# A change to a kernel

A Trainium2 kernel in Tile. Each change is traced through the code before it is run; then its result is given, and at the end why.

## The inputs

From the reference program:

~~~python
D_MODEL = 1024
BATCH = 1
SEQ = 1024
DEPTH = 1
D_MIX = 2 * D_MODEL
D_A = D_MIX // 2
D_B = D_MIX - D_A
A_GROUPS = 8
A_GROUP_DIM = D_A // A_GROUPS
A_CHUNK = 128
B_HEADS = 4
B_DK = D_B // 2 // B_HEADS
B_DV = D_B // B_HEADS
B_GATE_RANK = 16
B_GATE_TAU = 16.0
B_CHUNK = 64
D_IN = 3 * D_A + 2 * B_HEADS * B_DK + 2 * D_B + B_GATE_RANK
EPS = 1e-6
_first_inputs = first_inputs
_narrow_inputs = first_inputs
D_PLE = 256
M_HEADS = 4
M_HEAD_DIM = 128
M_WIDTH = M_HEADS * M_HEAD_DIM
M_CONV = 5
M_CHUNK = 64
N_GATE = 4 * M_HEADS
A_HEADS = 8
A_KV_HEADS = 2
A_HEAD_DIM = 64
A_WIDTH = A_HEADS * A_HEAD_DIM
A_KV_WIDTH = A_KV_HEADS * A_HEAD_DIM
A_GROUP = A_HEADS // A_KV_HEADS
WINDOW = 128
A_BLOCK = 128
MIX_WIDTH = M_WIDTH + A_WIDTH
IN_WIDTH = 4 * M_WIDTH + N_GATE + A_WIDTH + 2 * A_KV_WIDTH
D_FF = ((-(-8 * D_MODEL // 3) + 255) // 256) * 256
ALPHA = (2 * DEPTH) ** 0.25
BETA = (8 * DEPTH) ** -0.25
LN_EPS = 1e-5
MH_EPS = 1e-6
_first_inputs_2 = second_inputs
def setup_inputs(seed=0):
    out = dict(first_inputs(seed))
    for name, value in second_inputs(seed + 1).items():
        if name != "x":
            out[name + "_2"] = value
    for name, value in third_inputs(seed + 2).items():
        if name != "x":
            out[name + "_3"] = value
    return out
def setup_inputs(seed=0):
    import zlib
    import numpy as np
    out = dict(_drawn_inputs(seed))
    spreads = {}
    factors = {}
    for name, (base, spread) in spreads.items():
        noise = np.random.default_rng([zlib.crc32(name.encode()), seed]).standard_normal(out[name].shape)
        drawn = base * np.exp(spread * noise) if base else spread * noise
        out[name] = __import__('jax').numpy.asarray(drawn.astype(out[name].dtype))
    for name, factor in factors.items():
        out[name] = (out[name] * factor).astype(out[name].dtype)
    return out
~~~

## The kernel

This version passes the check below. Parts that the changes do not touch are left out, as marked.

~~~python
import math
from contextlib import ExitStack
import numpy as np
import concourse.bass as bass
import concourse.tile as tile
from concourse import mybir
from concourse.masks import make_identity
F32 = mybir.dt.float32
F32R = mybir.dt.float32r
U32 = mybir.dt.uint32
AF = mybir.ActivationFunctionType
ALU = mybir.AluOpType
AX = mybir.AxisListType
PSUM = bass.MemoryType.PSUM
DRAM = bass.MemoryType.DRAM
S = 1024
D = 1024
P = 128
NT = S // P
KT = D // P
# ... lines 21 to 24 left out
class Core:
    def __init__(self, ctx, tc):
# ... lines 27 to 35 left out
        self.ps_tr = ctx.enter_context(tc.tile_pool(name="ps_tr", bufs=2, space=PSUM))
        self.ps_mx = ctx.enter_context(tc.tile_pool(name="ps_mx", bufs=3, space=PSUM))
        self.ps_pv = ctx.enter_context(tc.tile_pool(name="ps_pv", bufs=1, space=PSUM))
        self.dram = ctx.enter_context(tc.tile_pool(name="scratch", bufs=1, space=DRAM))
# ... lines 40 to 46 left out
    def piece(self, src, n=512, kp=KP, scale=None, pool=None):
# ... lines 48 to 51 left out
        if scale is None:
            nc.scalar.copy(w[:, 1], raw)
# ... lines 54 to 69 left out
    def new_T(self, T=None):
        halves = 2 if T is None else 1
        T = ([], []) if T is None else T
        for _ in range(halves):
# ... lines 74 to 76 left out
    def put_T(self, T, m, src, k0=0, kt=KT):
        nc = self.nc
        hi, lo = T[0][m // 4], T[1][m // 4]
        cs = slice((m % 4) * P, (m % 4) * P + P)
        for j in range(0, kt, 4):
            nk = min(4, kt - j)
            pt = self.ps_tr.tile([P, 4, P], F32, name="pt", tag="tr")
# ... lines 84 to 86 left out
    def part(self, hi, lo, src):
        self.nc.scalar.copy(hi, src)
        self.nc.vector.tensor_sub(lo, src, hi.bitcast(F32))
    def tm_steps(self, T, W, m, ps, c0, n, ks=None, start=True, stop=True, every=3):
        nc = self.nc
        hi, lo = T[0][m // 4], T[1][m // 4]
        cs = slice((m % 4) * P, (m % 4) * P + P)
# ... lines 94 to 128 left out
    def bc_row(self, pool, src, n=D, tag=None, bufs=None):
        t = pool.tile([P, n], F32, name="bc", tag=tag, **({} if bufs is None else {"bufs": bufs}))
        self.nc.sync.dma_start(t, src.to_broadcast([P, n]))
        return t
# ... lines 133 to 144 left out
def chain(*gens):
    for g in gens:
        yield from g
def after(ready, gen):
    while not ready():
        yield 0.0, 2.0
    yield from gen
class Stream:
    def __init__(self, gen, total):
        self.gen, self.total, self.spent, self.ready, self.over = gen, total, 0.0, 0.0, False
        self.base = self.past = 0.0
        self.goal = total
    def far(self):
        return self.base + (1.0 - self.base) * (self.spent - self.past) / self.goal
    def step(self, t, others):
        r = next(self.gen, StopIteration)
        if r is StopIteration:
            self.over = True
            return t
        if r[0] and not self.spent:
            self.base = min([s.far() for s in others if s.spent], default=0.0)
            self.base = min(max(self.base, 0.0), 0.99)
        self.spent += r[0]
        self.ready = t + r[0] + r[1]
        return t + r[0]
def weave(*streams, back=()):
    every = [*streams, *(s for s, _ in back)]
    for s in streams:
        s.goal, s.past, s.base = s.total - s.past, s.spent, 0.0
    for s, share in back:
        s.goal, s.past, s.base = max(share, 0.1), s.spent, 0.0
    for s in every:
        s.ready = 0.0
    t = 0.0
    while any(not s.over for s in streams):
        live = [s for s in every if not s.over]
        ready = [s for s in live if s.ready <= t] or [min(live, key=lambda s: s.ready)]
        s = min(ready, key=Stream.far)
        t = s.step(max(t, s.ready), [x for x in live if x is not s])
def ln_rows(c, x, sums, g, b, junk, eps=1e-5, sums2=None, fast=False):
# ... lines 185 to 187 left out
    if sums.shape[-1] == 2:
        nc.vector.tensor_scalar(nm, sums[:, 0:1], sums[:, 1:2], -1.0 / D, op0=ALU.add, op1=ALU.mult)
    else:
        nc.vector.tensor_scalar_mul(nm, sums, -1.0 / D)
    nc.scalar.activation(junk, x, AF.Square, bias=nm, accum_out=rs)
    nc.vector.tensor_scalar(rs, rs, 1.0 / D, eps, op0=ALU.mult, op1=ALU.add)
# ... lines 194 to 201 left out
def rows_of(c, w, ks, scale):
    out = []
    for x in range(0, len(ks), 2):
        k = ks[x:x + 2]
        at = slice(k[0], k[-1] + 1, max(k[-1] - k[0], 1))
# ... lines 207 to 209 left out
def out_early(c, w, scale, T, mix, runs, x, y, tile_x, tile_y, turned=()):
# ... lines 211 to 218 left out
    for m in range(NT):
        xt = tile_x(m, len(ks) * P)
        f = 0
        for a, b in runs:
            nc.sync.dma_start(xt[:, f:f + (b - a) * P], mix[m][:, a * P:b * P])
# ... lines 224 to 230 left out
    for j in range(2):
        W = rows_of(c, w[j], ks, scale)
        for m in range(NT):
            t = tile_y(m)
            cs = slice(j * 512, (j + 1) * 512)
            nc.sync.dma_start(t, x[m][:, cs])
            ps = c.mm_ps()
            yield from c.tm_steps(T, W, m, ps, 0, 512, ks=ks)
# ... lines 239 to 241 left out
def out_late(c, w, scale, T, ks, y, g, b, acc, T4, junk):
    nc = c.nc
    W = [rows_of(c, w[j], ks, scale) for j in range(2)]
    for m in range(NT):
        nc.sync.dma_start(acc[m], y[m])
        sm = c.small.tile([P, 2], F32, name="sm", tag="ss")
        for j in range(2):
            ps = c.mm_ps()
            yield from c.tm_steps(T, W[j], m, ps, 0, 512, ks=ks)
            a = acc[m][:, j * 512:(j + 1) * 512]
            nc.vector.scalar_tensor_tensor(a, a, 1.0, ps, op0=ALU.mult, op1=ALU.add, accum_out=sm[:, j:j + 1])
        ln_rows(c, acc[m], sm, g, b, junk)
        c.put_T(T4, m, acc[m])
        yield PASS * len(ks), 0.0
def block1(c, i, x1_out):
    nc, tc = c.nc, c.tc
    EPS = 1e-6
    cols, rows = i["cols"], i["rows"]
    with ExitStack() as ctx:
        pc = ctx.enter_context(tc.tile_pool(reuse_waits="tile", name="b1c", bufs=1))
        a_scr = c.dram.tile([NT, P, D], F32, name="a_scr", tag="a_scr")
        b_scr = c.dram.tile([NT, P, D], F32, name="b_scr", tag="b_scr")
        y_scr = c.dram.tile([NT, P, D], F32, name="y1", tag="y1")
        lr = pc.tile([16, S], F32, name="lr")
        with ExitStack() as actx:
            pa = actx.enter_context(tc.tile_pool(reuse_waits="tile", name="b1a", bufs=1))
            av = [pa.tile([P, D], F32, name=f"av{m}", tag=f"av{m}") for m in range(NT)]
            with ExitStack() as sctx:
                ps_ = sctx.enter_context(tc.tile_pool(reuse_waits="tile", name="b1p", bufs=2, side="right"))
                def load(m):
                    xt = ps_.tile([P, D], F32, name="xt", tag="xt", bufs=3)
# ... lines 273 to 275 left out
                preb = c.bc_row(ps_, rows["pre"], tag="pre", bufs=1)
                W = []
                T = c.new_T()
                for m in range(NT):
# ... lines 280 to 283 left out
                    jk = ps_.tile([P, D], F32, name="xs", tag="xs")
                    ss = c.small.tile([P, 1], F32, name="ss", tag="ss")
                    nc.scalar.activation(jk, xs[m], AF.Square, accum_out=ss)
                    nc.vector.tensor_scalar(ss, ss, 1.0 / D, EPS, op0=ALU.mult, op1=ALU.add)
# ... lines 288 to 301 left out
            agb = c.bc_row(pa, rows["a_ln_g"], tag="agb")
            abb = c.bc_row(pa, rows["a_ln_b"], tag="abb")
# ... lines 304 to 311 left out
            for half in range(2):
                ps = c.mm_ps(16)
                c.fm(T, W, half, ps, 0, 16)
                nc.scalar.copy(lr[:, half * 512:(half + 1) * 512], ps)
            nc.gpsimd.affine_select(wraw, wraw, pattern=[[0, 8], [-1, P]], compare_op=ALU.is_ge,
                                    fill=0.0, base=0, channel_multiplier=1)
            for g in range(0, 8, 4):
                pt = c.ps_tr.tile([P, 4, P], F32, name="pt", tag="tr")
                for j in range(4):
                    nc.tensor.transpose(pt[:, j], wraw[:, g + j], c.idn)
                nc.scalar.copy(wsT[:, g:g + 4], pt)
            for m in range(NT):
                st = c.small.tile([P, 2], F32, name="st", tag="st")
                c.ln_stats(av[m], D, st, eps=EPS)
# ... lines 326 to 355 left out
        with ExitStack() as gctx:
            pg = gctx.enter_context(tc.tile_pool(reuse_waits="tile", name="b1g", bufs=2))
# ... lines 358 to 371 left out
            def gates(h):
                t1 = pg.tile([P, S], F32, name="t1", tag="t1", bufs=1)
                t2 = pg.tile([P, S], F32, name="t2", tag="t2", bufs=1)
                for half in range(2):
                    ps = c.mx_ps()
                    sl = slice(half * 512, (half + 1) * 512)
# ... lines 378 to 397 left out
            def project(h, e1, e2, al):
# ... lines 399 to 403 left out
                for half in range(2):
                    sl = slice(half * 512, (half + 1) * 512)
                    tl = slice(half * 4, half * 4 + 4)
                    ps = c.mm_ps()
                    yield from c.fm_steps(T, W, half, ps, 0, P)
# ... lines 409 to 413 left out
                    yield from c.fm_steps(T, W, half, ps, P, P)
# ... lines 415 to 420 left out
            def values(h, W):
                v = pg.tile([P, NT, 256], F32, name="v", tag="v")
                for m in range(NT):
                    ps = c.mm_ps(n=256)
                    yield from c.tm_steps(T, W, m, ps, 256, 256)
                    nc.scalar.copy(v[:, m], ps)
                    yield PASS, 0.0
                return v
            def attend(h, q, qo, k0, ke, v, al):
# ... lines 430 to 439 left out
                for p in range(NT):
                    ts = slice(p * P, (p + 1) * P)
                    t1 = slice(p * P + 64, (p + 1) * P)
# ... lines 443 to 445 left out
                    kt = c.ps_tr.tile([P, 4, P], F32, name="pt", tag="tr")
# ... lines 447 to 451 left out
                    if p < NT - 1:
                        kz = pg.tile([P, P], F32, name="kz", tag="kt")
                        nc.scalar.copy(kz, kt[:, 0])
# ... lines 455 to 479 left out
            def gate_of(h):
                W = c.slab(i["w_bg"][h], n=256, kp=4)
                o = pg.tile([P, NT, 256], F32, name="o", tag="o")
                for m in range(NT):
                    ps = c.mm_ps(n=256)
                    yield from c.tm_steps(T, W, m, ps, 0, 256)
# ... lines 486 to 490 left out
            def heads():
                e = gates(0)
                for h in range(4):
                    if h == 3:
                        yield from gate_of(h)
                    q = yield from project(h, *e)
                    al, e = e[2], gates(h + 1) if h < 3 else None
                    v = yield from values(h, q[4])
                    if h < 3:
                        yield from gate_of(h)
                    ready[h] = (*q[:4], v, al)
            def attends():
                for h in range(4):
                    while h not in ready:
                        yield 0.0, 2.0
                    yield from attend(h, *ready[h])
                gate.clear()
            def part(m):
                xt = pg.tile([P, D], F32, name="xt", tag="q")
                nc.sync.dma_start(xt, b_scr[m])
                c.put_T(Tb, m, xt)
            def first_half():
                nonlocal Tb
                while len(ready) < 4:
                    yield 0.0, 2.0
                Ta = c.new_T()
                for m in range(NT):
                    xt = pg.tile([P, D], F32, name="xt", tag="q")
# ... lines 519 to 521 left out
                for j in range(2):
                    W = c.slab(i["w_out"][j])
                    for m in range(NT):
                        if j and m >= 4:
                            while gate:
# ... lines 527 to 530 left out
                        yield from c.tm_steps(Ta, W, m, ps, 0, 512)
                        y = pg.tile([P, 512], F32, name="y", tag="ke")
                        nc.scalar.copy(y, ps)
                        nc.sync.dma_start(y_scr[m][:, j * 512:(j + 1) * 512], y)
# ... lines 535 to 540 left out
            weave(Stream(heads(), 246), Stream(attends(), 90), Stream(first_half(), 90))
        with ExitStack() as octx:
            po_ = octx.enter_context(tc.tile_pool(reuse_waits="tile", name="b1o", bufs=1, side="right"))
            acc = [po_.tile([P, D], F32, name=f"acc{m}", tag=f"acc{m}") for m in range(NT)]
            postb = c.bc_row(po_, rows["post"], tag="postb")
            def norm(m):
                xt = po_.tile([P, D], F32, name="xt", tag="xt", bufs=2)
                nc.sync.dma_start(xt, i["x"][m])
                jk = po_.tile([P, D], F32, name="xs", tag="xs", bufs=2)
                ss = c.small.tile([P, 1], F32, name="ss", tag="ss")
                nc.scalar.activation(jk, acc[m], AF.Square, accum_out=ss)
                nc.vector.tensor_scalar(ss, ss, 1.0 / D, EPS, op0=ALU.mult, op1=ALU.add)
                c.rsqrt(ss, 1)
                nc.vector.scalar_tensor_tensor(acc[m], acc[m], ss, postb, op0=ALU.mult, op1=ALU.mult)
                nc.vector.tensor_add(acc[m], acc[m], xt)
                nc.sync.dma_start(x1_out[m], acc[m])
            for j in range(2):
                W = c.slab(i["w_out"][j], k0=8, k1=16, scale=bng)
                for m in range(NT):
                    if j == 0:
                        nc.sync.dma_start(acc[m], y_scr[m])
                    if j and m == 4:
                        T2 = c.new_T(([], []))
                    for x in {4: (0, 1), 5: (2,), 6: (3,)}.get(m, ()) if j else ():
                        c.put_T(T2, x, acc[x])
                    ps = c.mm_ps()
                    c.tm(Tb, W, m, ps, 0, 512)
                    a = acc[m][:, j * 512:(j + 1) * 512]
                    nc.vector.tensor_add(a, a, ps)
                    if j:
                        norm(m)
            c.new_T(T2)
            for m in range(4, NT):
# ... lines 574 to 580 stand in the diff
        self.c, self.i, self.T = c, i, T
        nc = c.nc
        cols = i["cols"]
        self.convw = pc.tile([P, 5, 8], F32, name="convw")
        nc.sync.dma_start(self.convw, cols["conv_w_2"])
        self.convb = pc.tile([P, 8], F32, name="convb")
        nc.sync.dma_start(self.convb, cols["conv_b_2"])
        for t in (self.convw.rearrange("p a b -> p (a b)"), self.convb):
            nc.vector.tensor_scalar_mul(t, t, 0.5)
        self.bg = pc.tile([P, 1], F32, name="bg")
        nc.sync.dma_start(self.bg, cols["b_gate_2"])
        self.ca, self.cwi, self.cem, self.cwa = (pc.tile([P, NT, 8], F32, name=n) for n in ("ca", "cwi", "cem", "cwa"))
        self.dec = pc.tile([P, 8, NT], F32, name="dec")
        self.m_scr = c.dram.tile([8, S], F32, name="m_scr", tag="m_scr")
        self.d_scr = c.dram.tile([8, NT], F32, name="d_scr", tag="d_scr")
        self.projected, self.done = {}, {}
    def gates(self, pr):
# ... lines 598 to 606 left out
        for half in range(2):
            ps = c.mm_ps()
            yield from c.fm_steps(self.T, W, half, ps, 0, P)
# ... lines 610 to 653 left out
        for src, dst in ((gi, self.ca), (gf, self.cwa), (rs, self.cwi), (b, self.cem)):
# ... lines 655 to 658 left out
            pt = c.ps_tr.tile([P, NT, 36], F32, name="pt", tag="tr")
# ... lines 660 to 674 left out
    def project(self, h):
# ... lines 676 to 678 left out
        for j in range(2):
            raw = self.raws[j]
            for half in range(2):
                ps = c.mm_ps()
                yield from c.fm_steps(self.T, W, half, ps, j * P, P)
                nc.scalar.copy(raw[:, 2 + half * 512:514 + half * 512], ps)
# ... lines 685 to 697 left out
        for m in range(NT):
            ps = c.mm_ps(n=256)
            yield from c.tm_steps(self.T, W, m, ps, 256, 256)
# ... lines 701 to 704 left out
    def mix(self, h, mix_scr):
# ... lines 706 to 718 left out
        while h not in self.projected:
# ... lines 720 to 722 left out
        hh = pg.tile([P, NT, P], F32, name="hh", tag="hh")
        seen = set()
        def chunk(n):
            ts = slice(n * P, (n + 1) * P)
            ps = c.mx_ps()
            nc.tensor.matmul(ps[:, :P], k[:, ts], q[:, ts], start=True, stop=True)
            pt = c.ps_tr.tile([P, 4, P], F32, name="pt", tag="tr")
# ... lines 730 to 733 left out
            nc.scalar.copy(kT[:, n], pt[:, 0])
        def step(d, n, C):
            r = 4 * d + h
            first = n == (0 if d == 0 else NT - 1)
# ... lines 738 to 744 left out
            if not first:
                nc.tensor.matmul(ps[:, 129:258], q[:, n * P:(n + 1) * P], C, start=True, stop=True)
            Cn = None
            if not last:
                Cn = pg.tile([P, 129], F32, name="C", tag="C", bufs=4)
                if first:
# ... lines 751 to 755 left out
            if first:
                nc.scalar.copy(cb, ps[:, 0:129])
# ... lines 758 to 765 left out
            if n in seen:
                nc.vector.scalar_tensor_tensor(hh[:, n], cb[:, :P], rd, hh[:, n], op0=ALU.mult, op1=ALU.add)
            else:
                nc.vector.tensor_scalar(hh[:, n], cb[:, :P], rd, None, op0=ALU.mult)
# ... lines 770 to 786 left out
        for n in range(NT):
            bn = c.small.tile([P, 6], F32, name="bn1", tag="bn1")
            nc.vector.bn_stats(bn, hh[:, n])
# ... lines 790 to 793 left out
        for n in range(NT):
            nc.vector.tensor_scalar(hh[:, n], hh[:, n], st[:, n, 0:1], rs[:, n:n + 1],
                                    op0=ALU.subtract, op1=ALU.mult)
        nc.vector.scalar_tensor_tensor(hh, to, 1.0, hh, op0=ALU.add, op1=ALU.mult)
        if h < 3:
            nc.sync.dma_start(mix_scr[:, :, h * P:(h + 1) * P].rearrange("m p n -> p m n"), hh)
        self.done[h] = hh
HALF = (slice(0, 64), slice(64, P))
class Window:
    def __init__(self, c, i, T, pool):
# ... lines 804 to 813 left out
        nc.sync.dma_start(self.sink, i["rows"]["attn_sink"].to_broadcast([P, 8]))
        nc.vector.tensor_scalar_mul(self.sink[:, 4:8], self.sink[:, 4:8], 16.0)
        self.projected, self.done, self.ready = set(), set(), False
    def kv(self):
# ... lines 818 to 821 left out
        for half in range(2):
            hs = slice(half * 512, (half + 1) * 512)
            vT = pool.tile([P, 512], F32, name="ao", tag="ao")
            for c0 in (P, 0):
                ps = c.mm_ps()
                yield from c.fm_steps(self.T, W, half, ps, c0, P)
                if c0:
                    nc.scalar.copy(vT, ps)
# ... lines 830 to 834 left out
            pt = c.ps_tr.tile([P, 4, P], F32, name="pt", tag="tr")
# ... lines 836 to 840 left out
    def stream(self, p, att_scr):
# ... lines 842 to 845 left out
        def queries(g):
            ts = slice(g % 2 * 256, g % 2 * 256 + 256)
            ps = c.mx_ps()[:, :256]
            yield from c.fm_steps([[t[g // 2][:, :, ts]] for t in self.T], W, 0, ps, 0, P)
# ... lines 850 to 860 left out
        yield from queries(0)
        yield from queries(1)
# ... lines 863 to 867 left out
        def scores(x):
# ... lines 869 to 871 left out
            b0, b1 = span(n)
            nk, j0 = (b1 - b0) * P, (b0 - n + 1) * P
            ps = c.mx_ps()
            qs, ks = slice(n % 2 * P, n % 2 * P + P), slice(b0 * P, b1 * P)
# ... lines 876 to 887 left out
        def turn(x, s):
            b0, b1 = span(x // 2)
            pt = c.ps_tr.tile([P, 4, P], F32, name="pt", tag="tr")
            for y in range(b1 - b0):
                nc.tensor.transpose(pt[:, y], s[:, y * P:(y + 1) * P], c.idn)
            pT = pool.tile([P, 3, P], F32, name="apT", tag="apT", bufs=2)
            nc.scalar.copy(pT[:, :b1 - b0], pt[:, :b1 - b0])
            return pT
        def weigh(n, pTs):
            b0, b1 = span(n)
# ... lines 898 to 900 left out
            for y in range(b1 - b0):
                for e in (1, 0):
                    me = slice(64 * e, 64 * e + 64)
                    nc.tensor.matmul(pv[me, n % 4], v[:, b0 + y, me], pTs[e][:, y], start=y == 0, stop=y == b1 - b0 - 1)
            if n % 4 == 3:
                o = pool.tile([P, 512], F32, name="ao", tag="ao")
                nc.scalar.copy(o, pv.rearrange("p a b -> p (a b)"))
                nc.sync.dma_start(att_scr[p][:, (n - 3) * P:(n + 1) * P], o)
        A, pTs = None, []
        for x in range(2 * NT + 2):
# ... lines 911 to 917 left out
            if x in (3, 7):
                yield from queries(x // 4 + 2)
        self.done.add(p)
def block2(c, i, T, x1_scr, x3_scr):
    nc, tc = c.nc, c.tc
    cols, rows = i["cols"], i["rows"]
    mix_scr = c.dram.tile([NT, P, D], F32, name="mix_scr", tag="mix_scr")
    att_scr = c.dram.tile([4, P, S], F32, name="att_scr", tag="att_scr")
    y_scr = c.dram.tile([NT, P, D], F32, name="y2", tag="y2")
    e_scr = c.dram.tile([NT, P, D], F32, name="e2", tag="e2")
    def ple(pool):
        T = ([], [])
        for half in range(2):
            raw = pool.tile([P, 2, 512], F32, name="praw", tag="e", bufs=2)
            nc.sync.dma_start(raw, i["pT_2"][:, :, half * 512:(half + 1) * 512])
            for t, n in zip(T, ("ph", "pl")):
                t.append(pool.tile([P, 2, 512], F32R, name=n, tag=f"{n}{half}"))
            c.part(T[0][half], T[1][half], raw)
        W = [c.slab(i["w2_ple_proj"][j], k0=0, k1=2) for j in range(2)]
        for m in range(NT):
            e = pool.tile([P, D], F32, name="e", tag="e", bufs=2)
            for j in range(2):
                ps = c.mx_ps()
                yield from c.tm_steps(T, W[j], m, ps, 0, 512)
                nc.scalar.copy(e[:, j * 512:(j + 1) * 512], ps)
                yield 2 * PASS, 0.0
            nc.sync.dma_start(e_scr[m], e)
    def pool(stack, name, side="left", bufs=1):
        return stack.enter_context(tc.tile_pool(reuse_waits="tile", name=name, bufs=bufs, side=side))
    with ExitStack() as ctx:
        mng = pool(ctx, "m_n").tile([P, 8], F32, name="mng")
# ... lines 949 to 962 stand in the diff
            heads = Stream(after(lambda: win.ready, chain(*(win.stream(p, att_scr) for p in range(4)))), 130)
            with ExitStack() as rctx:
                weave(Stream(lstm.gates(pool(rctx, "m_r", "right")), 12), Stream(win.kv(), 22), back=[(heads, 20)])
            c.pool_lo = True
            pg = pool(mctx, "m_g", "right")
            lstm.setup(pg)
            def out_gated():
                nonlocal T3
                while not (len(win.projected) == 4 and len(lstm.projected) == 4
                           and {0, 1, 2} <= lstm.done.keys() and len(win.done) == 4):
                    yield 0.0, 2.0
                T3 = c.new_T()
                yield from out_early(c, i["w2_out"], mng, T3, mix_scr, ((0, 3),), x1_scr, y_scr,
                                     lambda m, n: pg.tile([P, n], F32, name="xt", tag=f"raw{m % 2}"),
# ... lines 977 to 983 stand in the diff
                    nc.tensor.transpose(pt[:, x], lstm.done[3][:, 4 * half + x], c.idn)
                c.part(T3[0][half][:, 3], T3[1][half][:, 3], pt.rearrange("p a b -> p (a b)"))
        c.pool_lo = False
# ... lines 987 to 999 stand in the diff
                W = c.slab(i["w2_ffn_in"][g])
                hid = ([], [])
                for half in range(2):
                    hh = pf.tile([P, 2, 512], F32R, name="hh", tag=f"hh{half}")
                    hl = pf.tile([P, 2, 512], F32R, name="hl", tag=f"hl{half}")
                    for f in range(2):
                        pg = c.any_ps()
                        c.fm(T4, W, half, pg, f * P, P)
                        sg = pf.tile([P, 512], F32, name="sg", tag="sg")
                        nc.scalar.activation(sg, pg, AF.Silu)
                        pu = c.any_ps()
                        c.fm(T4, W, half, pu, 256 + f * P, P)
                        nc.vector.tensor_mul(sg, sg, pu)
                        nc.scalar.copy(hh[:, f], sg)
                        nc.vector.tensor_sub(hl[:, f], sg, hh[:, f].bitcast(F32))
                    hid[0].append(hh)
                    hid[1].append(hl)
                return hid
            def down(g, hid):
                W = [c.slab(i["w2_ffn_out"][j], k0=2 * g, k1=2 * g + 2) for j in range(2)]
                for m in range(NT):
                    for j in range(2):
                        ps = c.any_ps()
                        c.tm(hid, W[j], m, ps, 0, 512)
                        a = acc[m][:, j * 512:(j + 1) * 512]
# ... lines 1025 to 1033 left out
        with ExitStack() as lctx:
            pl = lctx.enter_context(tc.tile_pool(reuse_waits="tile", name="b2l", bufs=1))
# ... lines 1036 to 1038 left out
            for m in range(NT):
                if m == 4:
                    T5 = c.new_T(([], []))
                for x in {4: (0, 1), 5: (2,), 6: (3,)}.get(m, ()):
                    c.put_T(T5, x, acc[x])
                sm = c.small.tile([P, 2], F32, name="sm", tag="ss")
                for j in range(2):
                    cs = slice(j * 512, (j + 1) * 512)
# ... lines 1047 to 1049 left out
                    c.tm(T4, W[j], m, ps, 0, 512)
                    tg = pl.tile([P, 512], F32, name="tg", tag="tg", bufs=2)
                    nc.scalar.activation(tg, ps, AF.Tanh, scale=0.5)
                    nc.vector.scalar_tensor_tensor(tg, tg, 1.0, e, op0=ALU.add, op1=ALU.mult)
                    a = acc[m][:, cs]
                    nc.vector.scalar_tensor_tensor(a, tg, 0.5, a, op0=ALU.mult, op1=ALU.add,
                                                   accum_out=sm[:, j:j + 1])
                if m == 0:
                    rb = {r: c.bc_row(pl, rows[r], tag=r) for r in ("ln2_g_2", "ln2_b_2", "ln_in_g_3", "ln_in_b_3")}
                    junk = pl.tile([P, D], F32, name="junk")
                s2 = c.small.tile([P, 1], F32, name="sm1", tag="ss")
                ln_rows(c, acc[m], sm, rb["ln2_g_2"], rb["ln2_b_2"], junk, sums2=s2)
                ln_rows(c, acc[m], s2, rb["ln_in_g_3"], rb["ln_in_b_3"], junk, fast=True)
                nc.sync.dma_start(x3_scr[m], acc[m])
            c.new_T(T5)
            for m in range(4, NT):
                c.put_T(T5, m, acc[m])
    return T5
NFF3 = 16
NA_SPAN = (0, 8, 24, 32)
class Gdn:
    def __init__(self, c, i, T, pc):
        self.c, self.i, self.T = c, i, T
        nc = c.nc
        self.projected = set()
        self.done = {}
        self.rec_s = c.dram.tile([4, NT, P, 3 * P], F32, name="rec_s", tag="rec_s")
        self.rec_d = c.dram.tile([2, 4, NT, P, 3 * P], F32, name="rec_d", tag="rec_d")
        self.z_scr = c.dram.tile([NT, P, 512], F32, name="z_scr", tag="z_scr")
        self.g_scr = c.dram.tile([8, S], F32, name="g_scr", tag="g_scr")
        self.l_scr = c.dram.tile([8, 16], F32, name="l_scr", tag="l_scr")
        self.rq = pc.tile([P, 4, NT], F32, name="rq")
        self.convw = pc.tile([P, 5, 12], F32, name="convw3")
        nc.sync.dma_start(self.convw, i["cols"]["conv_w_3"])
        nc.vector.tensor_scalar_mul(self.convw, self.convw, 0.5)
        self.ones = pc.tile([P, 1], F32, name="ones")
        nc.vector.memset(self.ones, 1.0)
        self.gl = pc.tile([P, 8, 16], F32, name="gl")
# ... lines 1088 to 1093 stand in the diff
        alog = pr.tile([P, 1], F32, name="alog")
        nc.sync.dma_start(alog, self.i["cols"]["a_log_3"])
        dtb = pr.tile([P, 1], F32, name="dtb")
        nc.sync.dma_start(dtb, self.i["cols"]["dt_bias_3"])
        nc.scalar.activation(alog, alog, AF.Exp)
        nc.vector.tensor_scalar_mul(alog, alog, -1.0)
        W = c.slab(self.i["w3_ab"], n=P, kp=8)
        ga = pr.tile([R, S], F32, name="ga")
        gb = pr.tile([R, S], F32, name="gb")
        t1 = pr.tile([R, S], F32, name="t1")
        rs = pr.tile([R, S], F32, name="rs")
        nc.gpsimd.memset(ga, 0.0)
        nc.gpsimd.memset(gb, 0.0)
        for half in range(2):
            ps = c.mx_ps()
            yield from c.fm_steps(self.T, W, half, ps, 0, P)
# ... lines 1110 to 1145 left out
        for src, dst in ((gc, "gc"), (gb, "b"), (be, "be"), (rs, "eg"), (t1, "kd")):
# ... lines 1147 to 1152 left out
            pt = c.ps_tr.tile([P, NT, 36], F32, name="pt", tag="tr")
            for n in range(NT):
                nc.tensor.transpose(pt[:, n], tt[:, n * P:(n + 1) * P], c.idn[:R, :R])
            for d in range(2):
                ds_, ps_ = slice(4 * d, 4 * d + 4), slice(32 * d, 32 * d + 4)
# ... lines 1158 to 1162 left out
    def zslab(self, stage):
        c, nc = self.c, self.c.nc
        W = c.slab(self.i["w3_z"])
        for m in range(NT):
            ps = c.mm_ps()
            yield from c.tm_steps(self.T, W, m, ps, 0, 512)
            z = stage.tile([P, 512], F32, name="z", tag="nGr")
# ... lines 1170 to 1191 left out
    def stage1(self, h, pool, raws):
# ... lines 1193 to 1196 left out
        for j, half in (*order, (2, 0), (2, 1)):
            raw = raws[(3 * h + j) % len(raws)]
            ps = c.mm_ps()
            yield from c.fm_steps(T, W, half, ps, j * P, P)
            nc.scalar.copy(raw[:, 2 + half * 512:514 + half * 512], ps)
# ... lines 1202 to 1230 left out
        while not self.gated:
            yield 0.0, 2.0
        def decays(m):
            gr = pool.tile([P, 2, 2 * P], F32, name="gr", tag="gr")
            ts = slice(m * P, (m + 2) * P)
# ... lines 1236 to 1246 left out
        for m4 in range(0, NT, 4):
            gms = [decays(m4)]
            pv = c.ps_tr.tile([P, 4, P], F32, name="pt", tag="tr")
# ... lines 1250 to 1252 left out
            nc.scalar.copy(vt, pv)
            nc.sync.dma_start(self.rec_s[h, m4:m4 + 4][:, :, 2 * P:].rearrange("m p n -> p m n"), vt)
            pt = c.ps_tr.tile([P, 4, P], F32, name="pt", tag="tr")
# ... lines 1256 to 1261 left out
            pt = c.ps_tr.tile([P, 4, P], F32, name="pt", tag="tr")
# ... lines 1263 to 1265 left out
            nc.scalar.copy(kf, pt)
# ... lines 1267 to 1285 left out
    def invert(self, b, pool):
        c, nc = self.c, self.c.nc
        X = pool.tile([P, 32, 32], F32, name="iX", tag="iX")
        pr = pool.tile([P, 16 * 31], F32, name="ip", tag="ip")
        where = [(d, hh, k, ((d * 2 + hh) * 4 + k) * 8) for d in range(2) for hh in range(2) for k in range(4)]
        for d, hh, k, p0 in where:
            nc.sync.dma_start(X[p0:p0 + 8], self.rec_d[d, 2 * b + hh][:, 32 * k:32 * k + 32,
                                                                     P + 32 * k:P + 32 * k + 32])
        nc.gpsimd.affine_select(X, X, pattern=[[1, 32], [-1, 32]], compare_op=ALU.is_gt, fill=0.0, base=0,
                                channel_multiplier=0)
        nc.gpsimd.memset(X.rearrange("p a b -> p (a b)")[:, 0:1024:33], 1.0)
        for r in range(1, 32):
            row = pool.tile([P, 32], F32, name="irow", tag="irow", bufs=2)
            nc.vector.tensor_copy(row[:, 0:r], X[:, r, 0:r])
            for c0 in range(0, r, 16):
                n = min(16, r - c0)
                v = pr[:, :n * (r - c0)].rearrange("p (a b) -> p a b", a=n)
                nc.vector.tensor_mul(v, X[:, c0:r, c0:c0 + n].rearrange("p j c -> p c j"),
                                     row[:, None, c0:r].to_broadcast([P, n, r - c0]))
                nc.vector.tensor_reduce(X[:, r, c0:c0 + n], v, axis=AX.X, op=ALU.add)
            if r % 4 == 0:
                yield 0.0, 5.0
# ... lines 1308 to 1327 stand in the diff
            nc.sync.dma_start(rs_[:, 64:], self.rec_s[h, m])
            xl = pool.tile([P, 3, P], F32, name="xl", tag="xl", bufs=8)
            nc.sync.dma_start(xl.rearrange("p a b -> p (a b)"), self.rec_d[d, h, m])
            return m, rs_, xl
        def prep(m, rs_, xl):
            X, L, k, v = xl[:, 0], xl[:, 1], rs_[:, 192:320], rs_[:, 320:448]
            XT = pool.tile([P, P], F32, name="XT", tag="XT", bufs=4)
            nc.vector.transpose(XT, X)
# ... lines 1336 to 1358 stand in the diff
            nc.tensor.matmul(pt[:, P:2 * P], k, F, start=True, stop=True)
            if d == 0:
                nc.scalar.copy(v, pt[:, 0:P])
            else:
                nc.scalar.activation(v, pt[:, 0:P], AF.Copy, scale=cl["b"][:, m, r:r + 1])
            nc.vector.tensor_copy(rs_[:, 0:384].rearrange("p (a b) -> p a b", b=192)[:, :, 0:64],
                                  pt[:, P:2 * P].rearrange("p (a b) -> p a b", b=64))
            yield 0.43
        nxt = load(0)
        O = O(h)
        yield 0.0, 3.0
        for cost in prep(*nxt):
            yield cost, 1.0
        for n in range(NT):
# ... lines 1373 to 1378 left out
            for x in range(2):
                j = x if d == 0 else 1 - x
                me, ot = slice(64 * j, 64 * j + 64), slice(64 - 64 * j, 128 - 64 * j)
# ... lines 1382 to 1410 left out
        done(h)
    def scans(self, hs, pool, mix_scr):
# ... lines 1413 to 1418 left out
        def done(h):
# ... lines 1420 to 1427 left out
            jk = pool.tile([P, P], F32, name="gjk", tag="XT", bufs=4)
# ... lines 1429 to 1439 left out
            self.done[h] = o
            if h < 2:
                nc.sync.dma_start(mix_scr[:, :, h * P:(h + 1) * P].rearrange("m p n -> p m n"), o)
        return [(self.scan(h, d, pool, out, seen, done), 13.6) for h in hs for d in range(2)]
class Na:
    def __init__(self, c, i, T, pc):
        self.c, self.i, self.T = c, i, T
        nc = c.nc
        self.projected, self.done = set(), {}
# ... lines 1449 to 1453 left out
    def vslab(self, pool, tag):
        c, nc = self.c, self.c.nc
        W = c.slab(self.i["w3_nav"])
        for m in range(NT):
# ... lines 1458 to 1460 left out
            yield from c.tm_steps(self.T, W, m, ps, 0, 512)
            nc.scalar.copy(v[:, m % 2], ps)
# ... lines 1463 to 1465 left out
    def stream(self, p, pool, mix_scr):
# ... lines 1467 to 1470 left out
        for half in range(2):
            sl = slice(half * 512, half * 512 + 512)
            ps = c.mm_ps()
            yield from c.fm_steps(T, W, half, ps, 0, P)
# ... lines 1475 to 1478 left out
            yield from c.fm_steps(T, W, half, ps, P, P)
            nc.scalar.copy(k[:, sl], ps)
# ... lines 1481 to 1523 left out
        def turn(s, nk):
            pt = c.ps_tr.tile([P, 4, P], F32, name="pt", tag="tr")
# ... lines 1526 to 1529 left out
            if nk == 384:
                nc.scalar.copy(pT, pt[:, 0:3])
            else:
                nc.scalar.copy(pT[:, 0:2], pt[:, 0:2])
                nc.scalar.copy(pT[:96, 2], pt[:96, 2])
            return pT, nk
        def weigh(i, pT, nk):
# ... lines 1537 to 1549 left out
            nc.scalar.copy(oe, pv.rearrange("p (a b) -> p a b", b=64))
# ... lines 1551 to 1568 left out
        self.done[p] = o
        for half in range(2 if p < 3 else 0):
            for j in range(4):
                dst = mix_scr.rearrange("m p n -> (m p) n").rearrange("(a c) n -> a c n", c=64)
                nc.sync.dma_start(dst[8 * half:8 * half + 8, 16 * j:16 * j + 16, 512 + p * P:512 + (p + 1) * P],
                                  o[:, half * 4 + j].rearrange("p a b -> p (a b)"))
def block3(c, i, T, x3_scr, out):
    nc, tc = c.nc, c.tc
    cols, rows = i["cols"], i["rows"]
    mix_scr = c.dram.tile([NT, P, D], F32, name="mix3", tag="mix3")
    y_scr = c.dram.tile([NT, P, D], F32, name="y3", tag="y3")
    with ExitStack() as ctx:
        pc = ctx.enter_context(tc.tile_pool(reuse_waits="tile", name="b3c", bufs=1))
        ng = pc.tile([P, 8], F32, name="ng")
        nc.sync.dma_start(ng, cols["mixnorm_3"])
        gdn = Gdn(c, i, T, pc)
        na = Na(c, i, T, pc)
        def pool(stack, name, side):
            return stack.enter_context(tc.tile_pool(reuse_waits="tile", name=name, bufs=1, side=side))
        with ExitStack() as gctx:
            p1 = pool(gctx, "g1", "right")
# ... lines 1590 to 1595 left out
            gdn.masks(p1)
            first = Stream(gdn.stage1(0, p1, raws), 36)
            with ExitStack() as rctx:
                gates = Stream(gdn.gates(pool(rctx, "g_r", "left")), 12)
                values = Stream(after(lambda: 0 in gdn.projected, na.vslab(p1, "gm")), 41)
                weave(gates, back=[(first, 30), (values, 20)])
            gdn.clear(p1)
            pi = pool(ctx, "gi", "left")
            pn = pool(ctx, "na", "left")
            weave(first, values)
            staged = set()
            c.pool_lo = True
            def stages():
                for h in (1, 2, 3):
                    yield from gdn.stage1(h, p1, raws)
                    staged.add(h)
# ... lines 1612 to 1620 stand in the diff
            nonlocal T3
            while 3 not in na.projected or not {0, 1} <= gdn.done.keys() or 2 not in na.done:
                yield 0.0, 2.0
            T3 = c.new_T()
            yield from out_early(c, i["w3_out"], ng, T3, mix_scr, ((0, 2), (4, 7)), x3_scr, y_scr,
                                 lambda m, n: pi.tile([P, n], F32, name="xt", tag="iX"),
                                 lambda m: pi.tile([P, 512], F32, name="y", tag=("iX", "ip")[m % 2]))
        weave(*[Stream(chain(x, y), n + k) for (x, n), (y, k) in scans], Stream(gdn.invert(1, pi), 1),
              Stream(gdn.zgen, 100),
              Stream(chain(*(na.stream(p, pn, mix_scr) for p in (2, 3))), 85), Stream(out_gated(), 56))
        c.pool_lo = False
        for h in (2, 3):
            for half in range(2):
                pt = c.ps_tr.tile([P, 4, P], F32, name="pt", tag="tr")
                for x in range(4):
                    nc.tensor.transpose(pt[:, x], gdn.done[h][:, 4 * half + x], c.idn)
                c.part(T3[0][half][:, h], T3[1][half][:, h], pt.rearrange("p a b -> p (a b)"))
        for half in range(2):
            pt = c.ps_tr.tile([P, 4, 8, 16], F32, name="pt", tag="tr")
            for j in range(4):
                nc.tensor.transpose(pt[:, j].rearrange("p a b -> p (a b)"),
                                    na.done[3][:, half * 4 + j].rearrange("p a b -> p (a b)"), c.idn)
            hi, lo = (t[half][:, 7].rearrange("p (r j c) -> p j r c", j=4, c=16) for t in T3)
            c.part(hi, lo, pt)
    with ExitStack() as ctx:
        po = ctx.enter_context(tc.tile_pool(reuse_waits="tile", name="b3o", bufs=1))
        acc = [po.tile([P, D], F32, name=f"acc{m}", tag=f"acc{m}") for m in range(NT)]
        T4 = c.new_T()
        with ExitStack() as wctx:
            stage = wctx.enter_context(tc.tile_pool(reuse_waits="tile", name="b3s", bufs=1))
            g1 = c.bc_row(stage, rows["ln1_g_3"], tag="g1")
            b1 = c.bc_row(stage, rows["ln1_b_3"], tag="b1")
            run(out_late(c, i["w3_out"], ng, T3, (2, 3, 7), y_scr, g1, b1, acc, T4,
                     stage.tile([P, D], F32, name="junk")))
        pf = ctx.enter_context(tc.tile_pool(reuse_waits="tile", name="b3f", bufs=2))
        b1c = pf.tile([P, 32], F32, name="b1c", bufs=1)
        nc.sync.dma_start(b1c, cols["b1_3"])
        def up(g):
            W = c.slab(i["w3_1"][g], n=256, kp=4)
            hid = ([], [])
            for half in range(2):
                hh = pf.tile([P, 2, 512], F32R, name="hh", tag=f"hh{half}")
                hl = pf.tile([P, 2, 512], F32R, name="hl", tag=f"hl{half}")
                for f in range(2):
                    ps = c.any_ps()
                    c.fm(T4, W, half, ps, f * P, P)
                    r = pf.tile([P, 512], F32, name="r", tag="r")
                    F = 2 * g + f
                    nc.scalar.activation(r, ps, AF.Relu, bias=b1c[:, F:F + 1])
                    nc.scalar.activation(r, r, AF.Square)
                    nc.scalar.copy(hh[:, f], r)
                    nc.vector.tensor_sub(hl[:, f], r, hh[:, f].bitcast(F32))
                hid[0].append(hh)
                hid[1].append(hl)
            return hid
        b2b = c.bc_row(pf, rows["b2_3"], tag="b2b", bufs=1)
        g2 = c.bc_row(pf, rows["ln2_g_3"], tag="g2", bufs=1)
        junk = pf.tile([P, D], F32, name="junk", bufs=1)
        l2 = c.bc_row(pf, rows["ln2_b_3"], tag="l2", bufs=1)
        def down(g, hid):
            W = [c.slab(i["w3_2"][j], k0=2 * g, k1=2 * g + 2) for j in range(2)]
            for m in range(NT):
                if g == 1:
                    nc.gpsimd.tensor_add(acc[m], acc[m], b2b)
                if g == NFF3 - 1:
                    sm = c.small.tile([P, 2], F32, name="sm", tag="ss")
                for j in range(2):
                    ps = c.any_ps()
                    c.tm(hid, W[j], m, ps, 0, 512)
                    a = acc[m][:, j * 512:(j + 1) * 512]
# ... lines 1691 to 1697 left out
                if g == NFF3 - 1:
                    ln_rows(c, acc[m], sm, g2, l2, junk)
                    nc.sync.dma_start(out[m], acc[m])
# ... lines 1701 to 1728 left out
def _layout(a):
    cat = np.concatenate
    o = {}
    o["x"] = a["x"].reshape(NT, P, D)
# ... lines 1733 to 1756 left out
    o["w2_out"] = _pack(cat([w[:512]] + [w[512 + 64 * h:576 + 64 * h] for h in PAIRS]), 512)
# ... lines 1758 to 1768 left out
    for n in ("ln1_g_2", "ln1_b_2", "ln2_g_2", "ln2_b_2", "ln1_g_3", "ln1_b_3", "ln2_g_3", "ln2_b_3", "b2_3"):
# ... lines 1770 to 1793 left out
def layers(tc, ins, out):
    i = dict(ins)
    i["cols"] = {k[2:]: v for k, v in ins.items() if k.startswith("c_")}
    i["rows"] = {k[2:]: v for k, v in ins.items() if k.startswith("r_")}
    with ExitStack() as ctx:
        c = Core(ctx, tc)
        x1 = c.dram.tile([NT, P, D], F32, name="x1_scr", tag="x1_scr")
        x3 = c.dram.tile([NT, P, D], F32, name="x3_scr", tag="x3_scr")
# ... lines 1802 to 1804 left out
def kernel(**inputs):
    import concourse.bacc as bacc
    from concourse.bass_utils import run_bass_kernel_spmd
# ... lines 1808 to 1811 left out
    out = nc.dram_tensor("out_0", (NT, P, D), F32, kind="ExternalOutput").ap()
# ... lines 1813 to 1815 left out
    return np.asarray(r.results[0]["out_0"]).reshape(1, S, D)
~~~

## The check

Each version is built for the chip and then run in the instruction-level simulator with its race detector on. The run must end, and the outputs must be finite and agree with the reference within bounds. A version can fail by a data race, a semaphore race, a deadlock, NaN or inf, wrong values, a read of memory that it has not written, or a refusal by the build. The simulator fills memory that was never written with NaN and refuses most reads of bytes that still belong to an earlier tile. Tile gives a tile its slot at its first write; tiles of one tag take their slots in the order in which the code first writes them, while other ready work may be reordered; a deadlock over slots is found when the kernel is built. The race detector takes semaphore waits and drains, with what follows from them, as order. Queue order serves between TensorE's matmuls and transposes, except in the row-tile case below; on another engine it does not order a compute instruction's write after an earlier compute instruction's read, whatever the distance. It also counts as data races, when nothing orders them, two engines on one PSUM bank and 32-partition quadrant, reads included; two matmuls from different row tiles of one tiling mode into one bank and quadrant; and two Pool instructions in which different Q7 cores both read or both write the same 16 partitions, the cores being counted from each operand's start partition. A wait on an engine's compute instruction covers its earlier compute instructions. Most reads of SBUF or PSUM bytes last written under another tensor's name are refused, padding included.

## Change 1, to the kernel above

~~~diff
--- before.py
+++ after.py
@@ -574,7 +574,6 @@
                 c.put_T(T2, m, acc[m])
     return T2
 NFF2 = 11
-SH = 10
 PAIRS = (0, 4, 1, 5, 2, 6, 3, 7)
 class Lstm:
     def __init__(self, c, i, T, pc):
@@ -949,14 +948,8 @@
         nc.gpsimd.memset(mng[:, 4:8], 1.0)
         nc.sync.dma_start(mng[:, 0:4], cols["mlstm_norm_g_2"])
         T3 = None
-        lctx, ectx = ExitStack(), ExitStack()
+        lctx = ExitStack()
         lstm = Lstm(c, i, T, pool(lctx, "m_c"))
-        def embed():
-            while len(win.done) < 4:
-                yield 0.0, 2.0
-            wctx.close()
-            yield from ple(pool(ectx, "b2p"))
-        embeds = Stream(embed(), 21)
         with ExitStack() as mctx:
             wctx = ExitStack()
             win = Window(c, i, T, pool(wctx, "w_a"))
@@ -977,7 +970,9 @@
                                      lambda m: pg.tile([P, 512], F32, name="y", tag=f"raw{m % 2}"),
                                      [(4 + p, att_scr[p]) for p in range(4)])
             weave(Stream(chain(*(lstm.project(h) for h in range(4))), 164),
-                  Stream(chain(*(lstm.mix(h, mix_scr) for h in range(4))), 60), heads, Stream(out_gated(), 78), back=[(embeds, SH)])
+                  Stream(chain(*(lstm.mix(h, mix_scr) for h in range(4))), 60), heads, Stream(out_gated(), 78))
+            wctx.close()
+            embeds = ple(pool(lctx, "b2p"))
             for half in range(2):
                 pt = c.ps_tr.tile([P, 4, P], F32, name="pt", tag="tr")
                 for x in range(4):
@@ -987,13 +982,12 @@
         po = pool(ctx, "b2o", "right")
         acc = [po.tile([P, D], F32, name=f"acc{m}", tag=f"acc{m}") for m in range(NT)]
         T4 = c.new_T()
-        with lctx, ectx:
-            with ExitStack() as sctx:
-                stage = pool(sctx, "b2s")
-                g1 = c.bc_row(stage, rows["ln1_g_2"], tag="g1")
-                b1 = c.bc_row(stage, rows["ln1_b_2"], tag="b1")
-                weave(Stream(out_late(c, i["w2_out"], mng, T3, (3,), y_scr, g1, b1, acc, T4,
-                                      stage.tile([P, D], F32, name="junk")), 11), embeds)
+        with lctx:
+            stage = pool(lctx, "b2s")
+            g1 = c.bc_row(stage, rows["ln1_g_2"], tag="g1")
+            b1 = c.bc_row(stage, rows["ln1_b_2"], tag="b1")
+            weave(Stream(out_late(c, i["w2_out"], mng, T3, (3,), y_scr, g1, b1, acc, T4,
+                                  stage.tile([P, D], F32, name="junk")), 11), Stream(embeds, 21))
         with ExitStack() as fctx:
             pf = fctx.enter_context(tc.tile_pool(reuse_waits="tile", name="b2f", bufs=2))
             def up(g):
@@ -1088,6 +1082,7 @@
         self.cols = {n: pc.tile([P, NT, 8], F32, name="c_" + n, tag="c_" + n)
                      for n in ("gc", "ngc", "b", "nb", "be", "kd", "eg")}
         self.gated = False
+        self.Pm = {}
     def gates(self, pr):
         c, nc = self.c, self.c.nc
         R = 36
@@ -1308,20 +1303,11 @@
         for d, hh, k, p0 in where:
             nc.sync.dma_start(self.rec_d[d, 2 * b + hh][:, 32 * k:32 * k + 32, 32 * k:32 * k + 32], X[p0:p0 + 8])
         yield 0.0, 0.0
-    def consts3(self, pool):
-        nc = self.c.nc
-        self.Pz = {}
-        for d in range(2):
-            for hh in range(2):
-                t = self.Pz[d, hh] = pool.tile([P, P], F32, name=f"Pz{d}{hh}")
-                nc.gpsimd.memset(t, 0.0)
     def scan(self, h, d, pool, O, seen, done):
         c, nc = self.c, self.c.nc
         cl = self.cols
         r = 4 * d + h
         St = None
-        def halves(t, o):
-            return t.rearrange("p (a b) -> p a b", b=64)[:, :, o:o + 32]
         def load(n):
             m = n if d == 0 else NT - 1 - n
             rs_ = pool.tile([P, 448], F32, name="rs3", tag="rs3", bufs=8)
@@ -1336,23 +1322,24 @@
             if d == 0:
                 nc.gpsimd.tensor_scalar_mul(v, v, cl["b"][:, m, r:r + 1])
             yield 0.0
-            pP = c.ps_tr.tile([P, 512], F32, name="pt", tag="tr")[:, :64]
-            nc.tensor.matmul(pP, L, halves(XT, 32), start=True, stop=True)
-            Pm = self.Pz[d, h % 2]
-            for b in (slice(0, P),) if d else (slice(0, 32), slice(64, 96)):
-                nc.scalar.copy(halves(Pm, 32)[b], pP[b].rearrange("p (a b) -> p a b", b=32))
+            first, second = ([slice(o + 64 * b, o + 64 * b + 32) for b in range(2)] for o in (0, 32))
+            pP = c.ps_tr.tile([P, 512], F32, name="pt", tag="tr")[:32, :64].rearrange("p (a b) -> p a b", b=32)
+            for b in range(2):
+                nc.tensor.matmul(pP[:, b], L[:, first[b]], XT[:, second[b]], start=True, stop=True)
+            Pm = self.Pm[d, h % 2]
+            for b in range(2):
+                nc.scalar.copy(Pm[first[b]], pP[:, b])
             kd = L
             (nc.scalar.mul if d else nc.gpsimd.tensor_scalar_mul)(kd, k, cl["kd"][:, m, r:r + 1])
             nc.scalar.activation(k, k, AF.Copy, scale=cl["be"][:, m, r:r + 1])
             yield 0.11
-            pZ = c.ps_tr.tile([P, 512], F32, name="pt", tag="tr")[:, :64]
-            if d == 0:
-                nc.tensor.matmul(pZ, X, halves(Pm, 32), start=True, stop=True)
-                F, o = XT, 32
-            else:
-                nc.tensor.matmul(pZ, Pm, halves(X, 0), start=True, stop=True)
-                F, o = X, 0
-            nc.vector.tensor_add(halves(F, o), halves(F, o), pZ.rearrange("p (a b) -> p a b", b=32))
+            pZ = c.ps_tr.tile([P, 512], F32, name="pt", tag="tr")[:32, :64].rearrange("p (a b) -> p a b", b=32)
+            F = X if d else XT
+            for b in range(2):
+                x = X[:, first[b]]
+                nc.tensor.matmul(pZ[:, b], Pm if d else x, x if d else Pm, start=True, stop=True)
+            for b in range(2):
+                nc.vector.tensor_copy(F[second[b], first[b]] if d else F[first[b], second[b]], pZ[:, b])
             yield 0.11
             pt = c.ps_tr.tile([P, 512], F32, name="pt", tag="tr")
             nc.tensor.matmul(pt[:, 0:P], F, v, start=True, stop=True)
@@ -1612,9 +1599,12 @@
             weave(Stream(stages(), 110), Stream(after(lambda: 1 in staged, gdn.invert(0, pi)), 1),
                   Stream(chain(*(na.stream(p, pn, mix_scr) for p in (0, 1))), 85))
         p3 = pool(ctx, "g3", "right")
-        gdn.consts3(p3)
         gdn.zpool = pi
         gdn.zgen = gdn.zslab(pn)
+        for d in range(2):
+            for h in range(2):
+                gdn.Pm[d, h] = p3.tile([P, 32], F32, name=f"Pm{d}{h}")
+                nc.gpsimd.memset(gdn.Pm[d, h], 0.0)
         scans = zip(gdn.scans((0, 1), p3, mix_scr), gdn.scans((2, 3), p3, mix_scr))
         T3 = None
         def out_gated():
~~~

### Trace

1. Hunks in order.
 - `SH = 10` goes; its printed use is `back=[(embeds, SH)]`, which goes too.
 - block2: `ectx` and `embed()` go. `wctx.close()` and `embeds = ple(pool(lctx, "b2p"))` follow the second weave. Pool "b2s" moves into `lctx`, and `Stream(embeds, 21)` runs only beside `out_late`.
 - Gdn: `self.Pm = {}` is added; `consts3`, the [P, P] `Pz` tiles and `halves` go.
 - `prep`: pP and pZ become [32, 2, 32] views of a "tr" PSUM tile, each filled by two matmuls. `Pm` is [P, 32], and `tensor_add` into F becomes two `tensor_copy`.
 - block3: four `Pm{d}{h}` tiles are taken from p3 and cleared by Pool.

2. Pool nesting in block2. Left side before: m_n, m_c (`lctx`), w_a (`wctx`). After the weave, w_a closes on top of m_c, then b2p opens on m_c. Right side: m_g closes with `mctx`, then b2o opens. `with lctx` then opens b2s on b2p, and its exit closes b2s, b2p, m_c in that order. Last in is first out on both sides. Coexisting pools are m_c + b2p + b2s against b2o, and b2p against m_g earlier, which the removed code had as well. No space growth.

3. Does anything still need w_a when it closes? The weave loops `while any(not s.over for s in streams)`, and `heads` is one of those streams, so all four `win.stream` generators are exhausted. The lines after it read `lstm.done[3]`, a tile named "hh" from m_g, still open inside `mctx`. Closed.

4. Could a wait on `embeds` be lost? The old `embed()` waited on `len(win.done) < 4`. `out_gated` has its own wait on `win.done`, unchanged. `ple` is a generator, so its body starts in the third weave, while its pool is opened eagerly. `e_scr[m]` is written by `nc.sync.dma_start(e_scr[m], e)`; the weave ends only when both streams are over, before the b2l section. The DRAM tile is tracked, so its later readers are ordered after it.

5. Weight slots: does `ple`, now starting beside `out_late`, hold too many? `out_late` takes `rows_of` with ks=(3,) for j=0,1, so two pieces. `ple` takes `c.slab(..., k0=0, k1=2)` twice, which is two pieces if a piece covers two k. Four are live together. The slot count is on left-out lines. Yet `first_half` in block1 holds a whole `c.slab(i["w_out"][j])` over eight m, and `up`/`down` use a whole slab next to two more pieces, so the printed code already needs at least as many. There is no sign of a cycle. PSUM for `ple` comes from `c.mx_ps()`, each tile read by its copy at once.

6. Slices in `prep`. The generator gives first = [0:32, 64:96] for o=0 and second = [32:64, 96:128] for o=32. The first matmul at b=0 is lhsT `L[:, 0:32]` (K=128, M=32) and rhs `XT[:, 32:64]` (N=32), so the output is [32, 32], matching `pP[:, 0]`. At b=1 it is `L[:, 64:96]`, `XT[:, 96:128]` and `pP[:, 1]`. Shapes hold.

7. PSUM bits: both matmuls carry `start=True` into one bank and quadrant 0. The Trainium skill's PSUM page says the second clears the bits of the whole bank on that quadrant, not the data, and that this only harms a group still accumulating. Each group is one matmul, so pP[:, 0] keeps its values. Both use K=128 from partition 0, so there is a single row tile and TensorE queue order suffices.

8. Values of Pm. The old code stored rows 0:32 and 64:96 (all rows for d=1) of L.T @ XT[:, second]. New Pm rows 0:32 equal L[:,0:32].T @ XT[:,32:64], and rows 64:96 the counterpart. Dropped are the cross products such as rows 0:32 with columns 96:128, which involve L[96:128, 0:32], a term between two 64-step chunks. The scan processes them separately (`for x in range(2)`, `me` of 64), and a nonzero cross term would have mixed chunks in the passing `F`. So those are zero.

9. Values of pZ at d=0: lhsT `X[:, 0:32]`, rhs Pm [128, 32], giving X[:,0:32].T @ Pm. X holds 32-blocks on the diagonal, written by `invert`; the old `F += pZ` placed the missing block, so it started as zero. Hence only Pm rows 0:32 count, and the result goes to `F[0:32, 32:64]` of XT, as before. b=1 uses rows 64:96, and the row block of the other half meets zeros of X. Copy equals add onto zero. The writer of X's off-diagonal is left out, but the old product read all of X as finite values.

10. Values at d=1: lhsT Pm, rhs `X[:, first[b]]`, giving Pm.T @ X[:,first]. The old Pm also had rows 32:64 and 96:128, but X[:, first] is zero there, so dropping them changes nothing. The result goes to `X[32:64, 0:32]` and `X[96:128, 64:96]`, the old place. Both matmuls are issued before either copy changes X. F is then XT or X as before.

11. Are uncovered rows of Pm written? Rows 32:64 and 96:128 are read by the K=128 matmul; `nc.gpsimd.memset(gdn.Pm[d, h], 0.0)` fills all 128 rows. Keys (d, h) for h in 0,1 cover `self.Pm[d, h % 2]`. Each tile has its own name, as the four `ca, cwi, cem, cwa` tiles do without tags. `scans` is built after the clears and its generators run later.

12. Operand legality. `nc.scalar.copy(Pm[64:96], pP[:, 1])` reads PSUM partitions 0:32 and writes SBUF 64:96; `tensor_copy` goes from 0:32 to 0:32 or 64:96 at d=0, and to 32:64 or 96:128 at d=1. Starts are multiples of 32 with 32 partitions. The Vector page's held rule treats input and output start quadrants separately, so different ones only hold an instruction. Its hang needs two SBUF tensor inputs, and these copies have one PSUM input.

13. Ordering. Pm is rewritten by ScalarE at the next n after TensorE read it: cross-engine, tracked. On VectorE, `transpose(XT, X)` reads X and the copy later writes X or XT. TensorE waits for the transpose, ScalarE for pP, TensorE for Pm, and the copy for pZ, so a chain of waits orders them. `kd = L` is overwritten after both pP matmuls, another tracked cross-engine dependency. The "tr" tiles are read by one engine each, after both matmuls.

14. Weighing: no fault was found. The riskiest new access is the full-height read of [P, 32] Pm, closed by the whole-tile memset; next is replacing add by copy, closed by the block-diagonal X. What remains open is the left-out slot count and the masking of L. The forecast is a pass.

Verdict before the run: it passes the check (chance of passing: 87 in 100).

### Result

The version passed the check.

## Why change 1 passed

A near version failed with a data race:

~~~text
PsumBankConflict: PSUM bank conflict (core 0): PE WRITE(pt_21064) and the earlier PE WRITE(pt_21064) both use PSUM bank 2, partitions 0-31, and nothing orders them: the earlier instruction is PE instruction #12587 and engine PE is only synchronized with PE instructions through #12570. PSUM collision: two Tensor Engine matmuls from different row tiles (stationary operands at SBUF partitions 32 and 96, tiling mode 32x32) write the same PSUM bank quadrant (partitions 0-31 and 0-31) without ordering. The PE array runs different row tiles of one tiling mode concurrently; on trn2 this is NRT error 1004 (PSUM_COLLISION) at 4 or more fp32 columns per matmul and silently wrong sums at 1-2 columns.
[cut]
~~~

From that version to this one:

~~~diff
--- before.py
+++ after.py
@@ -1061,5 +1061,4 @@
     return T5
 NFF3 = 16
-PB = 4
 NA_SPAN = (0, 8, 24, 32)
 class Gdn:
@@ -1084,4 +1083,5 @@
                      for n in ("gc", "ngc", "b", "nb", "be", "kd", "eg")}
         self.gated = False
+        self.Pm = {}
     def gates(self, pr):
         c, nc = self.c, self.c.nc
@@ -1326,6 +1326,6 @@
             pP = c.ps_tr.tile([P, 512], F32, name="pt", tag="tr")[:32, :64].rearrange("p (a b) -> p a b", b=32)
             for b in range(2):
-                nc.tensor.matmul(pP[:, b], L[second[b], first[b]], XT[second[b], second[b]], start=True, stop=True)
-            Pm = pool.tile([96, 32], F32, name="Pm", tag="Pm", bufs=PB)
+                nc.tensor.matmul(pP[:, b], L[:, first[b]], XT[:, second[b]], start=True, stop=True)
+            Pm = self.Pm[d, h % 2]
             for b in range(2):
                 nc.scalar.copy(Pm[first[b]], pP[:, b])
@@ -1337,6 +1337,6 @@
             F = X if d else XT
             for b in range(2):
-                x = X[first[b], first[b]]
-                nc.tensor.matmul(pZ[:, b], Pm[first[b]] if d else x, x if d else Pm[first[b]], start=True, stop=True)
+                x = X[:, first[b]]
+                nc.tensor.matmul(pZ[:, b], Pm if d else x, x if d else Pm, start=True, stop=True)
             for b in range(2):
                 nc.vector.tensor_copy(F[second[b], first[b]] if d else F[first[b], second[b]], pZ[:, b])
@@ -1602,4 +1602,8 @@
         gdn.zpool = pi
         gdn.zgen = gdn.zslab(pn)
+        for d in range(2):
+            for h in range(2):
+                gdn.Pm[d, h] = p3.tile([P, 32], F32, name=f"Pm{d}{h}")
+                nc.gpsimd.memset(gdn.Pm[d, h], 0.0)
         scans = zip(gdn.scans((0, 1), p3, mix_scr), gdn.scans((2, 3), p3, mix_scr))
         T3 = None
~~~

The change's pP and pZ stages each put two matmuls into one PSUM tile on partitions 0-31. The easiest break was for the pair to come from different row tiles. `nc.tensor.matmul(pP[:, b], L[:, first[b]], XT[:, second[b]], start=True, stop=True)` takes all 128 partitions as the contraction for both b. Both matmuls then use the same rows, and TensorE queue order separates their writes.

The near version cut the operands to `L[second[b], first[b]]`, whose rows start at 32 and 96. Those are the message's "stationary operands at SBUF partitions 32 and 96, tiling mode 32x32", so the pP pair is the one named: no other matmul on the differing lines starts there. Its pZ pair, with `X[first[b], first[b]]` or `Pm[first[b]]` starting at 0 and 64, has the same shape; whether it also collides is not shown by the printed part of the message.

The rule is in the message and in the Trainium skill's PSUM page: different row tiles of one tiling mode may not write one bank and quadrant unordered.

Full height brings a debt. Pm rows 32:64 and 96:128 now enter the pZ product, and no copy writes them; `nc.gpsimd.memset(gdn.Pm[d, h], 0.0)` does. The two `start=True` flags clear bits, not data, and each group is one matmul.

On a chip. No chip run of this version is shown, and a pass in the simulator leaves that open.

The trace in hindsight. The forecast was right. Step 7 decided it: K=128 from partition 0 for both matmuls gives one row tile, the very point on which the near version failed. Step 11 closed the rows that full height adds, through the whole-tile memset. One sentence of step 13 is too wide: "The "tr" tiles are read by one engine each" holds for the pP and pZ tiles, but the unchanged third tile of `prep` is read by ScalarE (into `v`) and by VectorE (into `rs_`); the change does not touch those reads. Step 5 rested on left-out lines: the slot count of the weight pieces is not printed, and "at least as many" is a guess. Steps 8 and 9 inferred zero cross-chunk terms and zero off-diagonal blocks of X from the passing kernel. The pass settles these doubts for the check: the build found no slot deadlock, and the values agreed after add became copy. Step 14 ranked the Pm rows as the riskiest access, though the near run shows the row tiles were the closer danger.

To carry over. When one matmul is split into several that write the same PSUM bank and quadrant, compare the start partitions and heights of their stationary operands: different row tiles of one tiling mode need an order or separate banks or quadrants. Where full height is used instead, check that every extra contraction row has been written with zeros or finite values that meet zeros.
